# A change to a kernel

A Trainium2 kernel in raw Bass. Each change is traced through the code before it is run; then its result is given, and at the end why.

## The inputs

From the reference program:

~~~python
D_MODEL = 1024
BATCH = 1
SEQ = 256
DEPTH = 2
N_MEM = 256
EPS = 1e-6
NEG = -1e30
NSA_HEAD_DIM = 64
NSA_HEADS = (D_MODEL // 2) // NSA_HEAD_DIM
NSA_KV_GROUPS = 2
NSA_Q_WIDTH = NSA_HEADS * NSA_HEAD_DIM
NSA_KV_WIDTH = NSA_KV_GROUPS * NSA_HEAD_DIM
L_CMP = 32
D_CMP = 16
CMP_HIDDEN = 2 * NSA_HEAD_DIM
L_SLC = 64
N_SLC_SEL = 16
WINDOW = 512
Q_BLOCK = 128
FORCE_BONUS = 1.0e3
SGU_WIDTH = D_MODEL // 4
SGU_GROUPS = 4
SGU_CHUNK = 128
POOL_WIDTH = D_MODEL // 4
POOL_WINDOWS = (2, 4, 8, 16)
N_BRANCH = 3
IN_SPLITS = (NSA_Q_WIDTH, 6 * NSA_KV_WIDTH, 3 * NSA_HEADS, 2 * SGU_WIDTH, POOL_WIDTH, N_BRANCH * D_MODEL)
IN_WIDTH = NSA_Q_WIDTH + 6 * NSA_KV_WIDTH + 3 * NSA_HEADS + 2 * SGU_WIDTH + POOL_WIDTH + N_BRANCH * D_MODEL
XA_HEADS = 4
XA_HEAD_DIM = 128
XA_WIDTH = XA_HEADS * XA_HEAD_DIM
PEER_HEADS = 8
PEER_KEYS = 128
PEER_EXPERTS = PEER_KEYS * PEER_KEYS
PEER_QDIM = 128
PEER_TOPK = 16
PEER_BLOCK = 128
kernel_name = "hybrid_nsa_sgu_pool_peer_block"
~~~

The reference program's inputs, by name, type and shape:

~~~text
x: float32 [1, 256, 1024]
mem: float32 [1, 256, 1024]
mix_norm: float32 [2, 1024]
w_in: float32 [2, 1024, 5144]
nsa_q_norm: float32 [2, 64]
nsa_k_norm: float32 [2, 3, 64]
cmp_pe: float32 [2, 2, 32, 64]
cmp_w1: float32 [2, 2, 32, 64, 128]
cmp_w2: float32 [2, 2, 128, 64]
sgu_ln_g: float32 [2, 256]
sgu_ln_b: float32 [2, 256]
sgu_w: float32 [2, 4, 128, 128]
sgu_b: float32 [2, 4, 128]
pool_w: float32 [2, 4, 64, 64]
pool_scale: float32 [2, 256]
lift_a: float32 [2, 512, 1024]
lift_b: float32 [2, 256, 1024]
lift_c: float32 [2, 256, 1024]
w_out: float32 [2, 1024, 1024]
xa_norm: float32 [2, 1024]
mem_norm: float32 [2, 1024]
xa_wq: float32 [2, 1024, 512]
xa_wk: float32 [2, 1024, 512]
xa_wv: float32 [2, 1024, 512]
xa_q_norm: float32 [2, 128]
xa_k_norm: float32 [2, 128]
xa_wo: float32 [2, 512, 1024]
ffn_norm: float32 [2, 1024]
peer_wq: float32 [2, 1024, 1024]
peer_keys1: float32 [2, 128, 64]
peer_keys2: float32 [2, 128, 64]
peer_u: float32 [2, 16384, 1024]
peer_v: float32 [2, 16384, 1024]
~~~

## The kernel

This version passes the check below. Parts that the changes do not touch are left out, as marked.

~~~python
from contextlib import ExitStack
import numpy as np
import concourse.bass as bass
from concourse import mybir
F32 = mybir.dt.float32
F32R = mybir.dt.float32r
BF16 = mybir.dt.bfloat16
U32 = mybir.dt.uint32
ALU = mybir.AluOpType
ACT = mybir.ActivationFunctionType
AX = mybir.AxisListType
P = 128
DEPTH, D, S, MEM = 2, 1024, 256, 256
EPS, NEG = 1e-6, -1e30
HEADS, DK, KVG = 8, 64, 2
PAIRS = HEADS // 2
L_CMP, D_CMP, CMP_HID = 32, 16, 128
N_CMP = (S - L_CMP) // D_CMP + 1
NP_ = 16
SGU_W, SGU_G, POOL_W = 256, 4, 256
WINDOWS = (2, 4, 8, 16)
XH, XD = 4, 128
PH, KEYS, TOPK = 8, 128, 16
EXPERTS = KEYS * KEYS
T = S // P
KD = D // P
COL = 512
LOWEST = -3.0e38
PER_CHUNK = 4
SLOTS = 4
RAW = 2
HELD = RAW * PER_CHUNK
BLOCKS = (["mem_k", "mem_v", "z_q", "z_kv0", "z_kv1", "z_sgu"] + [f"z_m{i}" for i in range(6)]
          + ["lift_a0", "lift_b0", "lift_c0", "lift_a1", "lift_b1", "lift_c1"]
          + ["out0", "out1", "xq", "xo0", "xo1", "pq0", "pq1"])
DEPTH_OF = {"lift_a": 4, "lift_b": 2, "lift_c": 2, "xo": 4}
def pieces_of(block):
    return DEPTH_OF.get(block.rstrip("01"), KD)
FIRST = {}
_n = 0
for _b in BLOCKS:
    FIRST[_b] = _n
    _n += pieces_of(_b)
PROJ = _n
U_PIECES = V_PIECES = KEYS * 2
PIECES = PROJ + U_PIECES + V_PIECES
CHUNKS = PIECES // PER_CHUNK
LAST = {b: FIRST[b] + pieces_of(b) for b in BLOCKS}
PARITY = {b: i % 2 for i, b in enumerate(BLOCKS)}
assert PROJ % (2 * PER_CHUNK) == 0
USES = [(f"mem_T{i}", i) for i in range(4)] + [(f"mix_T{i}", i) for i in range(4)]
USES += [("mk_T0", 0), ("mk_T1", 1), ("zg", 2), ("raw_T0", 0), ("raw_T1", 1), ("kn_T0", 2), ("kn_T1", 3),
         ("q_T0", 0), ("q_T1", 1), ("hid", 2), ("pool_d0", 0), ("pool_d1", 1), ("cmp_k", 2), ("cmp_v", 3),
         ("mixed", 0), ("pool_y", 1), ("kc_T", 2), ("cmp_s", 3)]
UNITS = [(t, br, j) for t in range(T) for br in range(2) for j in range(PAIRS)]
USES += [("s0", 0), ("s1", 1)]
for _u in range(len(UNITS)):
    USES += [(f"p_T{_u}", 2)]
    if _u + 2 < len(UNITS):
        USES += [(f"s{_u + 2}", _u % 2)]
    if _u % PAIRS == 0:
        USES += [(f"o{_u // PAIRS}", 3)]
USES += [("pc_T", 0), ("oc0", 1), ("oc1", 2), ("br_T0", 3), ("br_T1", 0), ("br_T2", 1)]
USES += [(f"mg_T{i}", i) for i in range(4)] + [(f"xa_T{i}", i) for i in range(4)]
USES += [("xq_T0", 0), ("xq_T1", 1)]
XUNITS = [(t, j) for t in range(T) for j in range(XH // 2)]
USES += [("xs0", 0), ("xs1", 1)]
for _u in range(len(XUNITS)):
    USES += [(f"xp_T{_u}", 2)]
    if _u + 2 < len(XUNITS):
        USES += [(f"xs{_u + 2}", _u % 2)]
    if _u % 2 == 0:
        USES += [(f"xo_{_u // 2}", 3)]
USES += [("xo_T0", 0), ("xo_T1", 1)]
USES += [(f"ff_T{i}", i) for i in range(4)] + [(f"pq_T{i}", i) for i in range(4)]
USES += [(f"ps0_{i}", i) for i in range(4)] + [(f"ps1_{i}", i) for i in range(4)]
USES += [("slot_T0", 0), ("slot_T1", 1)]
G_TOK = 4
G_STEPS = S // G_TOK
HALF = KEYS // 2
assert G_STEPS == HALF
C_MIX, C_XA, C_FFN, C_MEM = 0, 8, 16, 24
C_QN, C_KN, C_XQN, C_XKN, C_PSC, C_SB, C_END = 32, 33, 36, 37, 38, 40, 44
K_ID, K_IO, K_CM, K_CN, K_C1, K_BM, K_I16 = 0, 128, 256, 512, 544, 576, 584
K_END = K_I16 + 16
OWN = [("memx", T * D), ("xn", T * D), ("mk", T * 512), ("mv", T * 512), ("mkT", XH * MEM), ("zkv", T * 768),
       ("zp", T * POOL_W), ("gates", T * 3072), ("ng", T * 24), ("knd", T * 512), ("KV2", 4 * S), ("blk", 2 * 16 * 32),
       ("w1", 4096), ("w2", 128), ("pe", 32), ("kTm", 2 * 4 * S), ("qT", PAIRS * S), ("ob", T * SGU_W),
       ("vn", T * SGU_W), ("sgw", 512), ("pw", 512), ("keys", 256), ("lnrow", 512), ("zgw", 192), ("tril", 128),
       ("pm", 1536), ("tmp", T * 512), ("cmp", 1024)]
REUSE = {"zq": ("memx", 0), "sg": ("memx", 1024), "rawd": ("mk", 0), "dT": ("mk", 0), "o": ("knd", 0),
         "junk": ("kTm", 0), "merged": ("w1", 0), "xo": ("gates", 4096), "pq": ("gates", 0), "pqT": ("gates", 2048),
         "sring": ("KV2", 0), "pT": ("blk", 0), "yT": ("vn", 0), "vblk": ("lnrow", 0)}
OFF = {}
_o = 0
for _name, _size in OWN:
    OFF[_name] = _o
    _o += _size
for _name, (_first, _in) in REUSE.items():
    OFF[_name] = OFF[_first] + _in
BIG = KEYS * S
assert _o <= BIG, _o
class Signal:
    def __init__(self, sem, per, primed=0):
        self.sem, self.per, self.primed, self.sent = sem, per, primed, 0
    def value(self, layer, k):
        return layer * self.per + (k + self.primed)
def stream_slot(n):
    return n % SLOTS
def trunk(nc, x, mem, stream, cols, parb, parr, lnrow, zgw, consts, pm, tril, out):
    ctx = ExitStack()
    with ctx:
        def sb(name, shape, dt=F32):
            return ctx.enter_context(nc.sbuf_tensor(name, shape, dt))
        def sem(name):
            return ctx.enter_context(nc.semaphore(name))
        raw = sb("raw", [P, RAW, PER_CHUNK, COL])
        w_hi = sb("w_hi", [P, SLOTS, COL], F32R)
        w_lo = sb("w_lo", [P, SLOTS, COL], F32R)
        X = sb("X", [P, T, D])
        h_hi = sb("h_hi", [P, KD, S], F32R)
        h_lo = sb("h_lo", [P, KD, S], F32R)
        big = sb("big", [P, BIG])
        eg = sb("eg", [P, 2, 2, S], F32R)
        cst = sb("cst", [P, K_END])
        col = sb("col", [P, C_END])
        zg_hi = sb("zg_hi", [P, KD, 24], F32R)
        zg_lo = sb("zg_lo", [P, KD, 24], F32R)
        zeros = sb("zeros", [P, 128], BF16)
        rout = sb("rout", [P, 2048])
        topv = sb("topv", [P, PH * 2 * 16])
        topi = sb("topi", [P, PH * 2 * 16], U32)
        topf = sb("topf", [P, PH * 2 * 16])
        cv = sb("cv", [P, T, PH, TOPK])
        ab = sb("ab", [P, 2, T, PH, TOPK])
        st = sb("st", [P, 96])
        def region(name, size, *dims):
            v = big[:, OFF[name]:OFF[name] + size]
            if not dims:
                return v
            names = "abcde"[:len(dims)]
            return v.rearrange(f"p ({' '.join(names)}) -> p {' '.join(names)}", **dict(zip(names[1:], dims[1:])))
        memx, xn, junk = (region(n, T * D, T, D) for n in ("memx", "xn", "junk"))
        mk, mv, zq, sg, ot, xo, tmp = (region(n, T * 512, T, 512) for n in ("mk", "mv", "zq", "sg", "o", "xo", "tmp"))
        mkT = region("mkT", XH * MEM, XH, MEM)
        zkv = region("zkv", T * 768, T, 6, 128)
        zp = region("zp", T * POOL_W, T, POOL_W)
        gates = region("gates", T * 3072, T, 3072)
        ng = region("ng", T * 24, T, 24)
        rawd = region("rawd", T * 512, T, 4, 2, DK)
        knd = region("knd", T * 512, T, 2, KVG, 2, DK)
        KV2 = region("KV2", 4 * S, 4, S)
        blk = region("blk", 1024, 2, 16, 2, 16)
        w1 = region("w1", 4096, 2, 16, 128)
        w2 = region("w2", 128, 2, DK)
        pe = region("pe", 32, 2, 16)
        kTm = region("kTm", 2 * 4 * S, 2, KVG, 2, S)
        qT = region("qT", PAIRS * S, PAIRS, S)
        sring = region("sring", 1024, 2, 2, 256)
        pT = region("pT", 1024, 2, 4, 128)
        vblk = region("vblk", 512)
        ob, vn = (region(n, T * SGU_W, T, SGU_W) for n in ("ob", "vn"))
        dT = region("dT", T * 512, T, 4, P)
        yT = region("yT", 512, 2, S)
        sgw = region("sgw", 512, SGU_G, P)
        pw = region("pw", 512, 4, P)
        keys = region("keys", 256)
        lnr = region("lnrow", 512)
        zgr = region("zgw", 192, KD, 24)
        trl = region("tril", 128)
        pmx = region("pm", 1536, 3, 4, P)
        merged = region("merged", T * D, T, D)
        pq = region("pq", T * D, T, D)
        pqT = region("pqT", PH * S, PH, S)
        cm = big[:, OFF["cmp"]:OFF["cmp"] + 1024]
        hidT = cm[:, 0:64].rearrange("p (c g n) -> p c g n", c=2, g=2)
        hid_rep = cm[:, 64:192].rearrange("p (g r n) -> p g r n", g=2, r=4)
        kcs = cm[:, 192:256]
        kcq = cm[:, 256:320]
        kcd = cm[:, 320:448].rearrange("p (a d) -> p a d", a=2)
        KcB = cm[:, 448:512].rearrange("p (g h n) -> p g h n", g=2, h=2)
        sc = cm[:, 512:768].rearrange("p (t h n) -> p t h n", t=2, h=8)
        pcT = cm[:, 768:1024].rearrange("p (t s) -> p t s", t=2)
        xqt, xqT = zq, region("qT", XH * S, XH, S)
        experts = big[:, :].rearrange("p (a t) -> p a t", t=S)
        ident = cst[:, K_ID:K_ID + P]
        iota = cst[:, K_IO:K_IO + P]
        cmask = cst[:, K_CM:K_CM + 256]
        cneg = cst[:, K_CN:K_CN + 32].rearrange("p (t n) -> p t n", t=2)
        cone = cst[:, K_C1:K_C1 + 32].rearrange("p (t n) -> p t n", t=2)
        bmask = cst[:, K_BM:K_BM + 8]
        iota16 = cst[:, K_I16:K_I16 + 16]
        rs = rout[:, :].rearrange("p (h f k) -> p h f k", h=PH, f=2)
        cand = rout[:, :].rearrange("p (h i j) -> p h i j", h=PH, i=TOPK)
# ... lines 195 to 213 left out
        acc = ctx.enter_context(nc.psum_tensor("acc", [P, 4, COL], F32))
        aux = ctx.enter_context(nc.psum_tensor("aux", [P, 4, COL], F32))
        chunk_in = [sem(f"chunk_in{r}") for r in range(RAW)]
        hi_ready = sem("hi_ready")
        lo_ready = sem("lo_ready")
        used = sem("used")
        PER = dict(
            layer_free=1,
# ... lines 222 to 231 left out
            cv_ready=1, w_exp=1, w_ready=1,
            u_out=KEYS, hot_ready=4 * S, g_full=2 * G_STEPS, g_out=2 * G_STEPS,
            eg_hi=KEYS, eg_ready=KEYS, v_out=1,
            acc_free0=sum(v == 0 for v in PARITY.values()), acc_free1=sum(v == 1 for v in PARITY.values()))
        PRIMED = dict(layer_free=1, u_out=4, g_out=2, acc_free0=1, acc_free1=1)
        sig = {n: Signal(sem(n), per, PRIMED.get(n, 0)) for n, per in PER.items()}
# ... lines 238 to 251 left out
        def bank(name):
            return aux[:, turn[name][0], :]
        class Engine:
            def __init__(self, eng, layer, own=None):
                self.e, self.layer, self.own, self.n = eng, layer, own, 0
            def wait(self, name, k=None):
                s = sig[name]
                self.e.wait_ge(s.sem, s.value(self.layer, s.per if k is None else k))
            def wait_filled(self, use):
                b, j = turn[use]
                self.e.wait_ge(filled[b].sem, filled[b].value(self.layer, j + 1))
            def wait_drained(self, use):
                b, j = turn[use]
                self.e.wait_ge(drained[b].sem, drained[b].value(self.layer, j + 1))
            def wait_bank_free(self, use):
                b, j = turn[use]
                self.e.wait_ge(drained[b].sem, drained[b].value(self.layer, j))
            def wait_block(self, block):
                i = BLOCKS.index(block)
                s = sig[f"acc_free{i % 2}"]
                self.e.wait_ge(s.sem, s.value(self.layer, i // 2 + 1))
            def wait_pieces(self, n):
                self.e.wait_ge(used, self.layer * PIECES + (SLOTS + n))
            def settle(self):
                self.e.sem_inc(settled, 1)
            def step(self, ins, name=None, drains=None, block=None):
                if drains is not None:
                    b, j = turn[drains]
                    ins.then_inc(drained[b].sem, 1)
                    drained[b].sent += 1
                    self.wait_drained(drains)
                elif block is not None:
                    s = sig[f"acc_free{BLOCKS.index(block) % 2}"]
                    ins.then_inc(s.sem, 1)
                    s.sent += 1
                    self.wait_block(block)
                elif name is not None:
                    s = sig[name]
                    ins.then_inc(s.sem, 1)
                    s.sent += 1
                    self.e.wait_ge(s.sem, s.value(self.layer, s.sent))
                else:
                    self.n += 1
                    ins.then_inc(self.own, 1)
                    self.e.wait_ge(self.own, self.n)
        block = ctx.enter_context(nc.Block())
        @block.sync
        def _(sp):
            sp.dma_start(X[:], x.rearrange("(t p) d -> p t d", p=P)).then_inc(x_in, 16)
            with sp.Fori(0, DEPTH * CHUNKS // RAW) as i:
                for r in range(RAW):
                    sp.wait_ge(lo_ready, i * (RAW * PER_CHUNK) + (r + 1) * PER_CHUNK)
                    sp.dma_start(raw[:, r], stream[bass.ds(i * RAW + r, 1)].rearrange(
                        "o p (k c) -> p (o k) c", c=COL)).then_inc(chunk_in[r], 16)
            sp.wait_ge(sig["layer_free"].sem, 1 + DEPTH)
            sp.dma_start(out.rearrange("(t p) d -> p t d", p=P), X[:]).then_inc(out_done, 16)
            sp.wait_ge(out_done, 16)
        @block.gpsimd
        def _(pool):
            pool.sem_inc(lo_ready, HELD)
            with pool.Fori(0, DEPTH * PIECES // (RAW * PER_CHUNK)) as i:
                for k in range(RAW * PER_CHUNK):
                    pool.wait_ge(hi_ready, i * (RAW * PER_CHUNK) + (k + 1))
                    pool.wait_ge(used, i * (RAW * PER_CHUNK) + (k + 1))
                    nc.gpsimd.tensor_tensor(w_lo[:, k % SLOTS, :], raw[:, k // PER_CHUNK, k % PER_CHUNK, :],
                                            w_hi[:, k % SLOTS, :].bitcast(F32), ALU.subtract).then_inc(lo_ready, 1)
        @block.scalar
        def _(act):
            act.dma_start(cst[:], consts).then_inc(const_in, 16)
            with act.Fori(0, DEPTH) as layer:
                a = Engine(act, layer, act_step)
                done = [0]
                PER_TURN = RAW * PER_CHUNK
                TURNS = CHUNKS // RAW * 16
                def hi_piece(k, turn_value, free_value):
                    act.wait_ge(chunk_in[(k // PER_CHUNK) % RAW], turn_value)
                    act.wait_ge(used, free_value)
                    nc.scalar.activation(w_hi[:, k % SLOTS, :], raw[:, (k // PER_CHUNK) % RAW, k % PER_CHUNK, :],
                                         ACT.Copy).then_inc(hi_ready, 1)
                def hi(n):
                    for _ in range(n):
                        k = done[0]
                        hi_piece(k, layer * TURNS + (k // PER_TURN + 1) * 16, layer * PIECES + (k + 1))
                        done[0] += 1
                        for m in range(6):
                            if done[0] == LAST[f"z_m{m}"] + SLOTS:
                                read_gates(m)
                def read_gates(m):
                    b = f"z_m{m}"
                    a.wait_pieces(LAST[b])
                    for t in range(T):
                        a.step(nc.scalar.activation(gates[:, t, m * COL:(m + 1) * COL], acc[:, PARITY[b] * 2 + t, :],
                                                    ACT.Sigmoid), block=b if t == T - 1 else None)
                def hi_T(name, k0, nk, gain=None):
                    a.wait_filled(name)
                    src = bank(name).rearrange("p (k t) -> p k t", t=S)
                    for k in range(nk):
                        scale = 1.0 if gain is None else col[:, gain + k:gain + k + 1]
                        a.step(nc.scalar.activation(h_hi[:, k0 + k, :], src[:, k, :], ACT.Copy, scale=scale),
                               "hi_T" if k == nk - 1 else None)
                def squares(srcs, first):
                    for n, src in enumerate(srcs):
                        a.step(nc.scalar.activation(junk[:, n % 2, :], src, ACT.Square,
                                                    accum_out=ssx[:, first + n:first + n + 1]),
                               "x_sq" if n == len(srcs) - 1 else None)
                def root(v, mean, done_name, k=1):
                    a.wait(mean, k)
                    a.step(nc.scalar.activation(v, v, ACT.Sqrt), done_name)
                hi(SLOTS)
                a.wait("layer_free", 0)
                for dst, src in ((col[:], cols), (memx, None)):
                    src = mem.rearrange("(t p) d -> p t d", p=P) if src is None else \
                        src[bass.ds(layer, 1)].rearrange("o p c -> p (o c)")
                    act.dma_start(dst, src).then_inc(sig["mem_in"].sem, 16)
                for name, size, src in (("w1", 4256, parb), ("sgw", 1280, parr), ("zgw", 192, zgw)):
                    act.dma_start(big[:, OFF[name]:OFF[name] + size],
                                  src[bass.ds(layer, 1)].rearrange("o p c -> p (o c)")).then_inc(sig["params"].sem, 16)
                act.dma_start(lnr, lnrow[bass.ds(layer, 1)].broadcast_to((P, 512))).then_inc(sig["params"].sem, 16)
                act.dma_start(trl, tril).then_inc(sig["params"].sem, 16)
                act.dma_start(big[:, OFF["pm"]:OFF["pm"] + 1536], pm).then_inc(sig["params"].sem, 16)
                a.wait("mem_in")
                squares([memx[:, 0, :], memx[:, 1, :], X[:, 0, :], X[:, 1, :]], 0)
                root(ssx, "x_mean", "x_sqrt", 1)
                for i in range(4):
                    hi_T(f"mem_T{i}", 2 * i, 2, C_MEM + 2 * i)
                hi(16)
                for i in range(4):
                    hi_T(f"mix_T{i}", 2 * i, 2, C_MIX + 2 * i)
                root(ssh[:, 0:8], "mk_mean", "mk_sqrt")
                hi(32)
                root(ssh, "qk_mean", "qk_sqrt")
                a.wait_pieces(LAST["z_sgu"])
                for t in range(T):
                    a.step(nc.scalar.activation(sg[:, t, :], acc[:, PARITY["z_sgu"] * 2 + t, :], ACT.Gelu_apprx_tanh),
                           block="z_sgu" if t == T - 1 else None)
                a.wait_filled("zg")
                a.step(nc.scalar.activation(ng, bank("zg")[:, 0:48].rearrange("p (t c) -> p t c", t=T), ACT.Sigmoid),
                       drains="zg")
                root(mvr[:, :, 1], "ln_mean", "ln_sqrt")
                hi(6)
                a.wait_filled("hid")
                a.step(nc.scalar.activation(hidT[:, :, :, 0:N_CMP], bank("hid")[:, 0:64].rearrange(
                    "p (c g n) -> p c g n", c=2, g=2)[:, :, :, 0:N_CMP], ACT.Gelu_apprx_tanh), drains="hid")
                hi(3)
                a.wait("kc_mean")
                a.step(nc.scalar.activation(ssk[0:32], ssk[0:32], ACT.Sqrt), "kc_sqrt")
                hi(7)
                a.wait("cs_ready")
                a.step(nc.scalar.activation(sc, sc, ACT.Exp), "cs_exp")
                for u, (t, br, j) in enumerate(UNITS):
                    w = P * (t + 1)
                    a.wait("s_ready", u + 1)
                    for h in range(2):
                        a.step(nc.scalar.activation(sring[:, u % 2, h, 0:w], sring[:, u % 2, h, 0:w], ACT.Exp,
                                                    bias=nmx[:, u % 2, h:h + 1],
                                                    accum_out=sums[:, (t * 2 + br) % 2, 2 * j + h:2 * j + h + 1]),
                               "p_exp" if h == 1 else None)
                    hi(2)
                for i in range(3):
                    hi_T(f"br_T{i}", 2 * i, 2)
                for k in range(2):
                    a.step(nc.scalar.activation(h_hi[:, 6 + k, :], yT[:, k, :], ACT.Copy), "hi_T" if k else None)
                hi(16)
                for i in range(4):
                    hi_T(f"mg_T{i}", 2 * i, 2)
                hi(16)
                a.wait_block("out1")
                squares([X[:, 0, :], X[:, 1, :]], 2)
                root(ssx[:, 2:4], "x_mean", "x_sqrt", 2)
                for i in range(4):
                    hi_T(f"xa_T{i}", 2 * i, 2, C_XA + 2 * i)
                hi(8)
                root(ssh[:, 0:8], "xq_mean", "xq_sqrt")
                for u, (t, j) in enumerate(XUNITS):
                    a.wait("xs_ready", u + 1)
                    for h in range(2):
                        a.step(nc.scalar.activation(sring[:, u % 2, h, :], bank(f"xs{u}")[:, h * MEM:(h + 1) * MEM],
                                                    ACT.Exp, scale=XD ** -0.5, bias=nmx[:, u % 2, h:h + 1],
                                                    accum_out=sums[:, t, 2 * j + h:2 * j + h + 1]),
                               **(dict(drains=f"xs{u}") if h else {}))
                for i in range(2):
                    hi_T(f"xo_T{i}", 2 * i, 2)
                hi(8)
                a.wait_block("xo1")
                squares([X[:, 0, :], X[:, 1, :]], 2)
                root(ssx[:, 2:4], "x_mean", "x_sqrt", 3)
                for i in range(4):
                    hi_T(f"ff_T{i}", 2 * i, 2, C_FFN + 2 * i)
                hi(16)
                assert done[0] == PROJ + SLOTS
                for half in range(2):
                    with act.Fori(0, HALF // 4) as i:
                        for r in range(8):
                            k = PROJ + SLOTS + half * HALF * 2 + r
                            hi_piece(k, layer * TURNS + i * 16 + (k // PER_TURN + 1) * 16,
                                     layer * PIECES + i * 8 + (k + 1))
                            if r % 2:
                                q = r // 2
                                act.wait_ge(used, layer * PIECES + i * 8 + (k + 1))
                                nc.scalar.activation(
                                    experts[:, bass.ds(i * 4 + (half * HALF + q), 1), :].rearrange("p o t -> p (o t)"),
                                    acc[:, q, 0:S], ACT.Gelu_apprx_tanh).then_inc(sig["u_out"].sem, 1)
                    if half == 0:
                        a.wait("cv_ready")
                        a.step(nc.scalar.activation(slot_w, slot_w, ACT.Exp), "w_exp")
                sig["u_out"].sent += KEYS
                with act.Fori(0, V_PIECES // 8 - 1) as i:
                    for r in range(8):
                        k = PROJ + U_PIECES + SLOTS + r
                        hi_piece(k, layer * TURNS + i * 16 + (k // PER_TURN + 1) * 16,
                                 layer * PIECES + i * 8 + (k + 1))
                done[0] = PIECES - SLOTS
                hi(SLOTS)
                a.settle()
                act.sem_clear(act_step)
        @block.tensor
        def _(pe_):
            pe_.sem_inc(used, SLOTS)
            pe_.wait_ge(const_in, 16)
            with pe_.Fori(0, DEPTH) as layer:
                e = Engine(pe_, layer)
                done = [0]
                hcount = [0]
                def fill(ins, use):
                    b, _ = turn[use]
                    ins.then_inc(filled[b].sem, 1)
                    filled[b].sent += 1
                def transposes(use, sources, waited=False):
                    if not waited:
                        e.wait_bank_free(use)
                    at = 0
                    for src in sources:
                        rows = src.shape[0]
                        ins = pe_.transpose(bank(use)[:, at:at + rows], src, ident[0:rows, 0:rows])
                        at += rows
                    fill(ins, use)
                def rows_T(uses, src):
                    for i, use in enumerate(uses):
                        transposes(use, [src[:, t, k * P:(k + 1) * P] for k in (2 * i, 2 * i + 1) for t in range(T)])
                piece_block = [(b, k, LAST[b] - FIRST[b]) for b in BLOCKS for k in range(pieces_of(b))]
                rows_of = {"lift_b": 4, "lift_c": 6}
                def take(n):
                    for _ in range(n):
                        b, k, depth = piece_block[done[0]]
                        if k == 0:
                            i = BLOCKS.index(b)
                            s = sig[f"acc_free{i % 2}"]
                            pe_.wait_ge(s.sem, s.value(layer, i // 2))
                        pe_.wait_ge(lo_ready, layer * PIECES + (HELD + done[0] + 1))
                        slot = done[0] % SLOTS
                        kt = rows_of.get(b.rstrip("01"), 0) + k
                        for t in range(T):
                            dst = acc[:, PARITY[b] * 2 + t, :]
                            ts = slice(t * P, (t + 1) * P)
                            pe_.matmul(dst, h_hi[:, kt, ts], w_hi[:, slot, :], start=(k == 0), stop=False)
                            pe_.matmul(dst, h_hi[:, kt, ts], w_lo[:, slot, :], start=False, stop=False)
                            ins = pe_.matmul(dst, h_lo[:, kt, ts], w_hi[:, slot, :], start=False, stop=(k == depth - 1))
                        ins.then_inc(used, 1)
                        done[0] += 1
                def rows_ready():
                    hcount[0] += 1
                    e.wait("h_ready", hcount[0])
                e.wait("layer_free", 0)
# ... lines 515 to 528 left out
                for t in range(T):
                    for k in range(KD):
                        ts = slice(t * P, (t + 1) * P)
                        dst = bank("zg")[:, t * 24:(t + 1) * 24]
                        pe_.matmul(dst, h_hi[:, k, ts], zg_hi[:, k, :], start=(k == 0), stop=False)
# ... lines 534 to 555 left out
                for t in range(T):
                    use = f"pool_d{t}"
                    e.wait_bank_free(use)
                    for g in range(4):
                        dst = bank(use)[0:DK, g * P:(g + 1) * P]
                        chans = slice(g * DK, (g + 1) * DK)
                        ins = pe_.matmul(dst, zp[:, t, chans], pmx[:, t, g, :], start=True, stop=(t == 0))
                        if t:
# ... lines 564 to 607 left out
                def scores(u):
                    t, br, j = UNITS[u]
                    w = P * (t + 1)
                    e.wait_bank_free(f"s{u}")
                    fill(pe_.matmul(bank(f"s{u}")[:, 0:2 * w], qT[:, j, t * P:(t + 1) * P], kTm[:, br, j // 2, :, 0:w],
                                    start=True, stop=True), f"s{u}")
# ... lines 614 to 658 left out
                def xscores(u):
                    t, j = XUNITS[u]
                    e.wait_bank_free(f"xs{u}")
                    for h in range(2):
                        ins = pe_.matmul(bank(f"xs{u}")[:, h * MEM:(h + 1) * MEM], xqT[:, 2 * j + h, t * P:(t + 1) * P],
                                         mkT[:, 2 * j + h, :], start=True, stop=True)
                    fill(ins, f"xs{u}")
# ... lines 666 to 698 left out
                for t in range(T):
                    for i in range(4):
# ... lines 701 to 705 left out
                        fill(ins, use)
                def weights_step(i, s, half):
                    pe_.wait_ge(sig["g_out"].sem, layer * (2 * G_STEPS) + i * 4 + (half * G_STEPS + s + 1))
                    pe_.wait_ge(sig["hot_ready"].sem, layer * (4 * S) + i * (8 * G_TOK)
                                + (half * 2 * S + 2 * G_TOK * (s + 1)))
                    for r in range(G_TOK):
                        ins = pe_.matmul(aux[:, s % 2, r * HALF:(r + 1) * HALF], hots[:, s % 2, r, 0:P],
                                         hots[:, s % 2, r, P:P + HALF], start=True, stop=True)
                    ins.then_inc(sig["g_full"].sem, 1)
                for half in range(2):
                    if half:
                        e.wait("w_ready")
                        transposes("slot_T0", [ab[:, w, t, :, :] for w in range(2) for t in range(T)])
# ... lines 719 to 721 left out
                        e.settle()
                    with pe_.Fori(0, HALF // 4) as i:
                        for r in range(8):
                            q, kh = r // 2, r % 2
                            if kh == 0:
                                if half:
                                    weights_step(i, q, 0)
                                pe_.wait_ge(sig["u_out"].sem, layer * KEYS + i * 4 + (half * HALF + q + 1))
                            pe_.wait_ge(lo_ready, layer * PIECES + i * 8 + (HELD + PROJ + half * 2 * HALF + r + 1))
                            for k in range(4):
                                kt = kh * 4 + k
                                wh = w_hi[:, r % SLOTS, k * P:(k + 1) * P]
                                pe_.matmul(acc[:, q, 0:S], wh, h_hi[:, kt, :], start=(kt == 0), stop=False)
                                pe_.matmul(acc[:, q, 0:S], wh, h_lo[:, kt, :], start=False, stop=False)
                                ins = pe_.matmul(acc[:, q, 0:S], w_lo[:, r % SLOTS, k * P:(k + 1) * P], h_hi[:, kt, :],
                                                 start=False, stop=(kt == KD - 1))
                            ins.then_inc(used, 1)
                pe_.wait_ge(zero_set, 1)
                pe_.wait_ge(sig["u_out"].sem, layer * KEYS + (KEYS + 4))
                for q in range(4):
                    pe_.matmul(acc[:, q, :], zeros[:], zeros[:, 0:1].broadcast_to((P, COL)), start=True, stop=False)
                for half in range(2):
                    with pe_.Fori(0, HALF // 4) as i:
                        for r in range(8):
                            q, dh = r // 2, r % 2
                            if dh == 0:
                                if half == 0:
                                    weights_step(i, q, 1)
                                pe_.wait_ge(sig["eg_ready"].sem, layer * KEYS + i * 4 + (half * HALF + q + 1))
                            pe_.wait_ge(lo_ready, layer * PIECES + i * 8
                                        + (HELD + PROJ + U_PIECES + half * 2 * HALF + r + 1))
                            slot = r % SLOTS
                            for t in range(T):
                                ts = slice(t * P, (t + 1) * P)
                                dst = acc[:, 2 * t + dh, :]
                                pe_.matmul(dst, eg[:, q % 2, 0, ts], w_hi[:, slot, :], start=False, stop=False)
                                pe_.matmul(dst, eg[:, q % 2, 0, ts], w_lo[:, slot, :], start=False, stop=False)
                                ins = pe_.matmul(dst, eg[:, q % 2, 1, ts], w_hi[:, slot, :], start=False, stop=False)
                            ins.then_inc(used, 1)
                for q in range(4):
                    ins = pe_.matmul(acc[:, q, :], zeros[:], zeros[:, 0:1].broadcast_to((P, COL)), start=False, stop=True)
                ins.then_inc(sig["v_out"].sem, 1)
        @block.vector
        def _(dve):
            V = nc.vector
# ... lines 767 to 774 left out
            dve.sem_inc(sig["layer_free"].sem, 1)
            with dve.Fori(0, DEPTH) as layer:
                d = Engine(dve, layer, dve_step)
                hiT = [0]
                x_n = [0]
                def stt(o, i0, s, i1, op0, op1):
                    return V.scalar_tensor_tensor(out=o, in0=i0, scalar=s, in1=i1, op0=op0, op1=op1)
                def lo_T(name, k0, nk, gain=None, src=None, last=False):
# ... lines 783 to 786 left out
                    for k in range(nk):
                        dst, hi = h_lo[:, k0 + k, :], h_hi[:, k0 + k, :].bitcast(F32)
                        if gain is None:
                            ins = V.tensor_tensor(dst, src[:, k, :], hi, ALU.subtract)
                        else:
                            ins = stt(dst, src[:, k, :], col[:, gain + k:gain + k + 1], hi, ALU.mult, ALU.subtract)
                        if k == nk - 1 and name is not None:
                            d.step(ins, drains=name)
                        else:
# ... lines 796 to 799 left out
                def mean(v, n, name):
                    d.step(V.tensor_scalar(v, v, 1.0 / n, EPS, ALU.mult, ALU.add), name)
                def rows_norm(v, src, dst, name):
                    for t in range(T):
                        d.step(V.tensor_scalar(dst[:, t, :], src[:, t, :], v[:, t:t + 1], None, ALU.mult),
                               name if t == T - 1 else None)
                def read_block(b, dsts):
                    d.wait_pieces(LAST[b])
                    n = len(dsts)
                    for i, (t, c0, c1, dst) in enumerate(dsts):
                        d.step(V.tensor_copy(dst, acc[:, PARITY[b] * 2 + t, c0:c1]), block=b if i == n - 1 else None)
                d.wait("x_sq", 1)
                mean(ssx, D, "x_mean")
# ... lines 813 to 887 left out
                for br in range(2):
# ... lines 889 to 891 left out
                    for h in range(2):
                        ps = slice(h * DK, (h + 1) * DK)
                        ins = V.tensor_scalar(kTm[ps, br, :, h, :], v[ps], col[ps, C_KN + 1 + br:C_KN + 2 + br], None, ALU.mult)
                        if h:
# ... lines 896 to 936 left out
                for t in range(T):
                    for g in range(SGU_G):
                        cs = slice(g * 64, (g + 1) * 64)
                        at = t * SGU_W + g * 64
                        ins = stt(ob[:, t, cs], bank("mixed")[:, at:at + 64], col[:, C_SB + g:C_SB + g + 1], sg[:, t, cs],
# ... lines 942 to 958 left out
                for h in range(2):
                    ps = slice(h * DK, (h + 1) * DK)
                    ins = V.tensor_scalar(KcB[ps, :, h, 0:N_CMP], kct[ps, :, 0:N_CMP], col[ps, C_KN:C_KN + 1], None, ALU.mult)
                    if h:
# ... lines 963 to 977 left out
                def unit_scores(u):
                    t, br, j = UNITS[u]
                    w = P * (t + 1)
                    use = f"s{u}"
                    mask = (cmask[:, P:2 * P] if t == 0 else cmask).unsqueeze(1).broadcast_to((P, 2, w))
                    d.wait_filled(use)
                    d.step(stt(sring[:, u % 2, :, 0:w], bank(use)[:, 0:2 * w].rearrange("p (h s) -> p h s", h=2), DK ** -0.5,
                               mask, ALU.mult, ALU.add), drains=use)
                    d.step(V.tensor_reduce(nmx[:, u % 2, :], sring[:, u % 2, :, 0:w], AX.X, ALU.max, negate=True), "s_ready")
                def combine(use, t, k, weights, first, done=None):
                    d.step(V.reciprocal(coef, weights))
                    d.step(V.tensor_tensor(coef, coef, ng[:, t, k:24:3], ALU.mult))
                    d.wait_filled(use)
                    dst = (ot if first else tmp)[:, t, :].rearrange("p (h c) -> p h c", h=8)
                    d.step(V.tensor_tensor(dst, bank(use).rearrange("p (h c) -> p h c", h=8),
                                           coef.unsqueeze(2).broadcast_to((P, 8, DK)), ALU.mult), drains=use)
                    if not first:
                        d.step(V.tensor_tensor(ot[:, t, :], ot[:, t, :], tmp[:, t, :], ALU.add), done)
                unit_scores(0)
                unit_scores(1)
# ... lines 998 to 1020 left out
                for n in range(2):
                    cs = slice(n * COL, (n + 1) * COL)
                    for i, b in enumerate((f"lift_a{n}", f"lift_b{n}", f"lift_c{n}")):
                        d.wait_pieces(LAST[b])
                        gs = slice(i * D + n * COL, i * D + (n + 1) * COL)
                        for t in range(T):
                            dst = merged[:, t, cs] if i == 0 else tmp[:, t, :]
                            d.step(V.tensor_tensor(dst, acc[:, PARITY[b] * 2 + t, :], gates[:, t, gs], ALU.mult),
                                   block=b if t else None)
                        if i:
# ... lines 1031 to 1034 left out
                def add_block(b, n):
                    d.wait_pieces(LAST[b])
                    for t in range(T):
                        v = X[:, t, n * COL:(n + 1) * COL]
                        d.step(V.tensor_tensor(v, v, acc[:, PARITY[b] * 2 + t, :], ALU.add), block=b if t else None)
                def x_norm(k, tag, gain):
                    d.wait("x_sq", k)
                    mean(ssx[:, 2:4], D, "x_mean")
                    d.wait("x_sqrt", k)
                    d.step(V.reciprocal(ssx[:, 2:4], ssx[:, 2:4]))
                    rows_norm(ssx[:, 2:4], X, xn, "xn_ready")
                    for i in range(4):
                        lo_T(f"{tag}_T{i}", 2 * i, 2, gain + 2 * i, last=i == 3)
# ... lines 1048 to 1063 left out
                def x_scores(u):
                    d.wait_filled(f"xs{u}")
                    m = nmx[:, u % 2, :]
                    d.step(V.tensor_reduce(m, bank(f"xs{u}").rearrange("p (h m) -> p h m", h=2), AX.X, ALU.max, negate=True))
                    d.step(V.tensor_scalar(m, m, XD ** -0.5, None, ALU.mult), "xs_ready")
# ... lines 1069 to 1146 left out
                d.step(V.tensor_copy(slot_w, bank("slot_T1")[:, 0:S]), drains="slot_T1")
                def one_hots(i, s, half):
                    for r in range(G_TOK):
                        t = i * (4 * G_TOK) + (s * G_TOK + r)
                        one = lambda v: v[:, bass.ds(t, 1)]
                        V.tensor_scalar(hots[:, s % 2, r, 0:P], iota, one(slot_b), None,
                                        ALU.is_equal).then_inc(sig["hot_ready"].sem, 1)
                        V.tensor_scalar(hots[:, s % 2, r, P:P + HALF], iota[:, half * HALF:(half + 1) * HALF],
                                        one(slot_a), one(slot_w), ALU.is_equal, ALU.mult).then_inc(sig["hot_ready"].sem, 1)
                def weigh(i, s, half):
                    dve.wait_ge(sig["g_full"].sem, layer * (2 * G_STEPS) + i * 4 + (half * G_STEPS + s + 1))
                    v = experts[:, half * HALF:(half + 1) * HALF, bass.ds(i * (4 * G_TOK) + s * G_TOK, G_TOK)]
                    v = v.rearrange("p a t -> p t a")
                    V.tensor_tensor(v, v, aux[:, s % 2, 0:G_TOK * HALF].rearrange("p (t a) -> p t a", t=G_TOK),
                                    ALU.mult).then_inc(sig["g_out"].sem, 1)
                def weighted(i, q):
                    src = experts[:, bass.ds(i * 4 + q, 1), :].rearrange("p o t -> p (o t)")
                    dve.wait_ge(used, layer * PIECES + i * 8 + (SLOTS + PROJ + U_PIECES + 2 * (q - 1)))
                    V.tensor_copy(eg[:, q % 2, 0, :], src).then_inc(sig["eg_hi"].sem, 1)
                    dve.wait_ge(sig["eg_hi"].sem, layer * KEYS + i * 4 + (q + 1))
                    V.tensor_tensor(eg[:, q % 2, 1, :], src, eg[:, q % 2, 0, :].bitcast(F32),
                                    ALU.subtract).then_inc(sig["eg_ready"].sem, 1)
                d.wait("u_out", HALF)
                one_hots(0, 0, 0)
                with dve.Fori(0, G_STEPS // 4 - 1) as i:
                    for q in range(4):
                        one_hots(i, q + 1, 0)
                        weigh(i, q, 0)
                last = G_STEPS // 4 - 1
                for q in range(4):
                    if q < 3:
                        one_hots(last, q + 1, 0)
                    weigh(last, q, 0)
                d.wait("u_out", KEYS)
                d.wait("g_out", G_STEPS)
                one_hots(0, 0, 1)
                weighted(0, 0)
                with dve.Fori(0, G_STEPS // 4 - 1) as i:
                    for q in range(4):
                        weighted(i, q + 1)
# ... lines 1187 to 1196 left out
                d.settle()
                with dve.Fori(HALF // 4, KEYS // 4) as i:
                    for q in range(4):
                        weighted(i, q)
                d.wait("eg_ready")
                d.wait("v_out")
                for t in range(T):
                    d.step(V.tensor_tensor(X[:, t, :].rearrange("p (n c) -> p n c", n=2),
                                           X[:, t, :].rearrange("p (n c) -> p n c", n=2),
                                           acc[:, 2 * t:2 * t + 2, :], ALU.add), "layer_free" if t else None)
                d.settle()
                dve.sem_clear(dve_step)
# ... lines 1209 to 1212 left out
def constants():
    c = np.zeros((P, K_END), np.float32)
    r = np.arange(P)
    c[:, K_ID:K_ID + P] = np.eye(P)
# ... lines 1217 to 1223 left out
    c[:, K_BM:K_BM + HEADS] = (r[:, None] // NP_) == np.arange(HEADS)[None, :]
    c[:, K_I16:K_I16 + TOPK] = np.arange(TOPK)[None, :]
    tril = (r[:, None] <= r[None, :]).astype(np.float32)
    pm = np.zeros((3, len(WINDOWS), S // T, P), np.float32)
# ... lines 1228 to 1234 left out
def layouts(inp):
    def proj(w, n):
        return w[:, n * COL:(n + 1) * COL].reshape(-1, P, COL)
    stream = np.empty((DEPTH, PIECES, P, COL), np.float32)
    for l in range(DEPTH):
        w_in = inp["w_in"][l]
# ... lines 1241 to 1249 left out
        parts += [proj(inp["xa_wo"][l], n) for n in range(2)] + [proj(inp["peer_wq"][l], n) for n in range(2)]
        stream[l, :PROJ] = np.concatenate(parts)
        u = inp["peer_u"][l].reshape(KEYS, KEYS, 2, 4, P).transpose(0, 2, 4, 3, 1)
        stream[l, PROJ:PROJ + U_PIECES] = u.reshape(U_PIECES, P, COL)
        v = inp["peer_v"][l].reshape(KEYS, KEYS, 2, COL).transpose(0, 2, 1, 3)
        stream[l, PROJ + U_PIECES:] = v.reshape(V_PIECES, P, COL)
    stream = stream.reshape(DEPTH * CHUNKS, PER_CHUNK, P, COL).transpose(0, 2, 1, 3).reshape(DEPTH * CHUNKS, P, -1)
    cols = np.zeros((DEPTH, P, C_END), np.float32)
    for name, c in (("mix_norm", C_MIX), ("xa_norm", C_XA), ("ffn_norm", C_FFN), ("mem_norm", C_MEM)):
        cols[:, :, c:c + KD] = inp[name].reshape(DEPTH, KD, P).transpose(0, 2, 1)
    cols[:, :, C_QN] = np.tile(inp["nsa_q_norm"], (1, 2))
    cols[:, :, C_KN:C_KN + 3] = np.tile(inp["nsa_k_norm"], (1, 1, 2)).transpose(0, 2, 1)
# ... lines 1262 to 1281 left out
_INS = ["x", "mem", "stream", "cols", "parb", "parr", "lnrow", "zgw", "consts", "pm", "tril"]
def kernel(**inputs):
    import concourse.bacc as _bacc
    from concourse.bass_utils import run_bass_kernel_spmd as _run
    arrays = layouts({k: np.asarray(v) for k, v in inputs.items()})
    nc = _bacc.Bacc("TRN2", target_bir_lowering=False, num_devices=1)
    aps = {k: nc.dram_tensor(k + "_dram", arrays[k].shape, mybir.dt.float32, kind="ExternalInput").ap() for k in _INS}
    out = nc.dram_tensor("out_dram", (S, D), mybir.dt.float32, kind="ExternalOutput").ap()
    trunk(nc, out=out, **aps)
    r = _run(nc, [{k + "_dram": arrays[k] for k in _INS}], core_ids=[0])
    return r.results[0]["out_dram"].reshape(1, S, D)
~~~

## The check

Each version is built for the chip and then run in the instruction-level simulator with its race detector on. The run must end, and the outputs must be finite and agree with the reference within bounds. A version can fail by a data race, a semaphore race, a deadlock, NaN or inf, wrong values, a read of memory that it has not written, or a refusal by the build. The simulator fills memory that was never written with NaN and refuses most reads of bytes that still belong to an earlier tile. The race detector takes semaphore waits and drains, with what follows from them, as order. Queue order serves between TensorE's matmuls and transposes, except in the row-tile case below; on another engine it does not order a compute instruction's write after an earlier compute instruction's read, whatever the distance. It also counts as data races, when nothing orders them, two engines on one PSUM bank and 32-partition quadrant, reads included; two matmuls from different row tiles of one tiling mode into one bank and quadrant; and two Pool instructions in which different Q7 cores both read or both write the same 16 partitions, the cores being counted from each operand's start partition. A wait on an engine's compute instruction covers its earlier compute instructions. Most reads of SBUF or PSUM bytes last written under another tensor's name are refused, padding included.

## Change 1, to the kernel above

~~~diff
--- before.py
+++ after.py
@@ -82,7 +82,7 @@
 C_MIX, C_XA, C_FFN, C_MEM = 0, 8, 16, 24
 C_QN, C_KN, C_XQN, C_XKN, C_PSC, C_SB, C_END = 32, 33, 36, 37, 38, 40, 44
 K_ID, K_IO, K_CM, K_CN, K_C1, K_BM, K_I16 = 0, 128, 256, 512, 544, 576, 584
-K_END = K_I16 + 16
+K_END = K_I16 + 16 + 1
 OWN = [("memx", T * D), ("xn", T * D), ("mk", T * 512), ("mv", T * 512), ("mkT", XH * MEM), ("zkv", T * 768),
        ("zp", T * POOL_W), ("gates", T * 3072), ("ng", T * 24), ("knd", T * 512), ("KV2", 4 * S), ("blk", 2 * 16 * 32),
        ("w1", 4096), ("w2", 128), ("pe", 32), ("kTm", 2 * 4 * S), ("qT", PAIRS * S), ("ob", T * SGU_W),
@@ -134,6 +134,7 @@
         cv = sb("cv", [P, T, PH, TOPK])
         ab = sb("ab", [P, 2, T, PH, TOPK])
         st = sb("st", [P, 96])
+        tblw = cst[:, K_END - 1:K_END]
         def region(name, size, *dims):
             v = big[:, OFF[name]:OFF[name] + size]
             if not dims:
@@ -439,29 +440,31 @@
                     hi_T(f"ff_T{i}", 2 * i, 2, C_FFN + 2 * i)
                 hi(16)
                 assert done[0] == PROJ + SLOTS
+                hi(2)
                 for half in range(2):
+                    a.step(nc.scalar.activation(tblw, tblw, ACT.Gelu_apprx_tanh))
                     with act.Fori(0, HALF // 4) as i:
-                        for r in range(8):
-                            k = PROJ + SLOTS + half * HALF * 2 + r
-                            hi_piece(k, layer * TURNS + i * 16 + (k // PER_TURN + 1) * 16,
-                                     layer * PIECES + i * 8 + (k + 1))
-                            if r % 2:
-                                q = r // 2
-                                act.wait_ge(used, layer * PIECES + i * 8 + (k + 1))
-                                nc.scalar.activation(
-                                    experts[:, bass.ds(i * 4 + (half * HALF + q), 1), :].rearrange("p o t -> p (o t)"),
-                                    acc[:, q, 0:S], ACT.Gelu_apprx_tanh).then_inc(sig["u_out"].sem, 1)
+                        for q in range(4):
+                            act.wait_ge(used, layer * PIECES + i * 8 + (PROJ + SLOTS + 2 * (half * HALF + q + 1)))
+                            nc.scalar.activation(
+                                experts[:, bass.ds(i * 4 + (half * HALF + q), 1), :].rearrange("p o t -> p (o t)"),
+                                acc[:, q, 0:S], ACT.Gelu_apprx_tanh).then_inc(sig["u_out"].sem, 1)
+                            for r in range(2):
+                                k = done[0] + 2 * q + r
+                                hi_piece(k, layer * TURNS + i * 16 + (k // PER_TURN + 1) * 16,
+                                         layer * PIECES + i * 8 + (k + 1))
+                    done[0] += 2 * HALF
                     if half == 0:
                         a.wait("cv_ready")
                         a.step(nc.scalar.activation(slot_w, slot_w, ACT.Exp), "w_exp")
                 sig["u_out"].sent += KEYS
                 with act.Fori(0, V_PIECES // 8 - 1) as i:
                     for r in range(8):
-                        k = PROJ + U_PIECES + SLOTS + r
+                        k = done[0] + r
                         hi_piece(k, layer * TURNS + i * 16 + (k // PER_TURN + 1) * 16,
                                  layer * PIECES + i * 8 + (k + 1))
-                done[0] = PIECES - SLOTS
-                hi(SLOTS)
+                done[0] += V_PIECES - 8
+                hi(PIECES - done[0])
                 a.settle()
                 act.sem_clear(act_step)
         @block.tensor
~~~

### Trace

1. The diff, hunk by hunk.
 - `K_END = K_I16 + 16 + 1`: `cst` goes from 600 to 601 columns, and `consts` with it.
 - `tblw = cst[:, K_END - 1:K_END]`: a view of column 600, shape [128, 1], F32, SBUF.
 - `hi(2)` before the half loop: two stream pieces into `w_hi`, with waits on `chunk_in` and `used` and increments of `hi_ready`.
 - A Gelu `a.step` on `tblw` per half: `act_step`.
 - The U loop is rewritten: per `q`, first a Gelu of `acc[:, q, 0:S]` into `experts`, then two pieces; `done[0] += 2 * HALF` per half.
 - The V loop starts at `done[0] + r`; `done[0] += V_PIECES - 8`; the tail is `hi(PIECES - done[0])`.

2. Hunk 1, space and bytes. The printed `sb` allocations add up to: raw 16384, w_hi and w_lo 16384, X 8192, h_hi and h_lo 16384, big 131072, eg 4096, cst 2404, col 176, zg pair 1536, zeros 256, rout 8192, topv/topi/topf 3072, cv 1024, ab 2048, st 384. That is 211604 bytes. The usable space, as the Trainium skill puts it, is about 208 KiB. The margin is about 1,200 bytes on printed lines; lines 195 to 213 are left out, and growth is 4 bytes plus any padding. Nothing printed exceeds the limit.

3. Who writes column 600? `c = np.zeros((P, K_END), np.float32)` makes the host array 601 wide, and `act.dma_start(cst[:], consts).then_inc(const_in, 16)` loads all of it. The dtypes and shapes match. `iota16` is `K_I16:K_I16 + 16`, columns 584 to 599, so no printed view but `tblw` reads column 600. The value is 0 unless a hidden constants line writes there, and nobody consumes the result.

4. Is the first `tblw` read ordered after that DMA? ScalarE has no printed wait on `const_in`. TensorE does: `pe_.wait_ge(const_in, 16)` precedes its layer loop, and ScalarE's `hi_T` calls `a.wait_filled(name)` on TensorE fills made after it. By the first `tblw` activation many such waits have passed, so the load is ordered through them. Between successive `tblw` activations, `step` waits on `act_step` itself. Both steps stand outside the inner `Fori`, so `self.n` matches the increments per layer, and `act.sem_clear(act_step)` resets as before. ACTIVATE in place on an SBUF F32 column is legal.

5. Numbers for the stream. The blocks give 6×8 + 6×8 + 2×(4+2+2) + 16 + 8 + 8 + 16 = 160, so `PROJ` = 160. U holds pieces 160 to 415, 128 per half: half 0 consumes 160 to 287 and half 1 consumes 288 to 415. V holds 416 to 671; `PIECES` = 672. `used` starts at 4 and gains 1 per piece consumed. `hi_piece(k)` waits `used >= k + 1` (layer 0), that is, until piece k − 4, the former owner of its slot, is consumed.

6. `hi(2)`: `done[0]` is 164, so pieces 164 and 165 wait for `used` 165 and 166, meaning pieces 160 and 161 consumed. TensorE at `q = 0` of half 0 needs `u_out >= 1`, primed with 4, and `lo_ready` for 160 and 161, whose high parts were made earlier. The removed loop also began with 164 and 165 before any Gelu. No `LAST[f"z_m{m}"] + SLOTS` equals these counts, so `read_gates` is not called. `done[0]` becomes 166.

7. Half 0, first trip (i = 0). At q = 0: `PROJ + SLOTS + 2 * (half * HALF + q + 1)` = 166, key 0 complete in bank 0, then Gelu; pieces 166 and 167 wait for `used` 167 and 168. At q = 1: `used >= 168`, Gelu of bank 1; pieces 168 and 169. Slots 2, 3, 0, 1 and raw indices `k % PER_CHUNK` follow. `(k // PER_TURN + 1) * 16` gives 336 for 166, and 352 for 168, with `i * 16` for each eight pieces, so `chunk_in` is right. The sequence is 164, 165, Gelu 0, 166, 167, Gelu 1, the same as the removed loop's order.

8. Middle trip, i = 8, q = 0: Gelu 32 waits for `used >= 64 + 166 = 230`, and 4 + 160 + 66 = 230 fits key 32. Pieces 230 and 231 wait for 231 and 232, pieces 226 and 227 consumed, which are key 33's. TensorE reaches them since `u_out` is primed by 4. This holds.

9. Last trip of half 0, i = 15, q = 3. Gelu 63 waits for `used >= 120 + 172 = 292`: 4 + 288 consumed = 292, exactly the end of half 0. Then r = 0: k = 166 + 6 = 172, effective piece 292, with wait `i * 8 + (k + 1)` = 120 + 173 = 293. That needs 289 consumed pieces, so piece 288, the first of half 1.

10. Can TensorE consume piece 288 yet? Its code for half 1 opens with `e.wait("w_ready")`, then `transposes("slot_T0", ...)`, and only then the `Fori` that consumes 288. The question is who raises `w_ready`. On ScalarE, after the half 0 loop, come `a.wait("cv_ready")` and `a.step(nc.scalar.activation(slot_w, slot_w, ACT.Exp), "w_exp")`. The VectorE lines that wait for `w_exp` and raise `w_ready` are left out (1069 to 1146). The printed names and order show the Exp of the slot weights feeding `w_ready`: the Exp is in place on `slot_w`, and VectorE later overwrites `slot_w` from `bank("slot_T1")`, a use filled in half 1. So the Exp must come between.

11. Following that chain: ScalarE sits at `used >= 293` with `used` at 292. It never reaches the Exp, so `w_exp` is not raised; VectorE cannot give `w_ready`; TensorE stays at its wait and `used` remains 292. In the removed loop the last piece of half 0 was 164 + 127 = 291, waiting for `used >= 292`, which half 0 itself supplies. The two-piece lead from `hi(2)`, with pieces placed after the Gelu, moves pieces 292 and 293 across the half boundary ahead of the Exp. The cycle does not depend on timing.

12. Remaining places. Half 1 would cover 294 to 421; pieces 420 and 421 need V pieces 416 and 417 consumed, but Gelu 127 is issued before them, so `u_out` reaches its full count and `weighted` can proceed. V: `done[0]` = 422, 31 trips cover 422 to 669, then 670, and `hi(2)` ends at 672. Counts agree.

13. Ranking. The space, column 600 and the totals close. The certain fault is the wait for `used >= 293` at the end of half 0 in layer 0, on every schedule, before any output is stored. Its one inference is that `w_ready` follows `w_exp`, which the printed names and the reuse of `slot_w` support strongly. The forecast is that the run stops in a deadlock among ScalarE, VectorE and TensorE.

Verdict before the run: it deadlocks (chance of passing: 4 in 100).

### Result

The version deadlocked.

~~~text
DeadlockException: Deadlock detected!
simulate(): machine quiescent with 9 timeline(s) still parked — deadlock:
  Core 0: DVE waits for ACT, ACT waits for PE, PE waits for DVE.
  The program has branches, so an instruction said to be still to come may never run.
  Core 0: DVE is stuck at I-6600 (TensorReduce, kernel.py:1143): w_exp (Sem147) is 0 and must be >= 1. ACT I-1656 (Activation, kernel.py:459) would add 1, but comes 6 instructions after I-1647, where ACT is stuck.
  Core 0: ACT is stuck at I-1647 (Activation, kernel.py:330): used (Sem104) is 292 and must be >= 293. PE I-1903 (Matmult, kernel.py:511) adds 1 on each pass of its loop, and PE is stuck in that loop at I-4389; 191 more instructions would add to it.
  Core 0: PE is stuck at I-4389 (RegisterAlu, just before kernel.py:488): w_ready (Sem148) is 0 and must be >= 1. DVE I-6604 (TensorTensor, kernel.py:1145) would add 1, but comes 2 instructions after I-6600, where DVE is stuck.
  Core 0: SP is stuck at I-7404 (FusedRegOps, just before kernel.py:305): lo_ready (Sem103) is 300 and must be >= 304. PL I-99 (TensorTensor, kernel.py:317) adds 1 on each pass of its loop, and PL is stuck in that loop at I-118; 7 more instructions would add to it.
  Core 0: PL is stuck at I-118 (EventSemaphore, just before kernel.py:317): hi_ready
~~~

## Trying a fix

Steps 9 to 11 found this fault: ACT's `used` at 292 against 293 is piece 292's wait, PE lacks `w_ready`, and DVE lacks `w_exp`. PL's line is cut at `hi_ready`. Pieces 292 and 293, and the analogous half 1 pair, must follow their half's end.

~~~diff
--- before.py
+++ after.py
@@ -441,8 +441,8 @@
                 hi(16)
                 assert done[0] == PROJ + SLOTS
-                hi(2)
                 for half in range(2):
+                    hi(2)
                     a.step(nc.scalar.activation(tblw, tblw, ACT.Gelu_apprx_tanh))
-                    with act.Fori(0, HALF // 4) as i:
+                    def trip(i, leads):
                         for q in range(4):
                             act.wait_ge(used, layer * PIECES + i * 8 + (PROJ + SLOTS + 2 * (half * HALF + q + 1)))
@@ -450,9 +450,12 @@
                                 experts[:, bass.ds(i * 4 + (half * HALF + q), 1), :].rearrange("p o t -> p (o t)"),
                                 acc[:, q, 0:S], ACT.Gelu_apprx_tanh).then_inc(sig["u_out"].sem, 1)
-                            for r in range(2):
+                            for r in range(2 if q < leads else 0):
                                 k = done[0] + 2 * q + r
                                 hi_piece(k, layer * TURNS + i * 16 + (k // PER_TURN + 1) * 16,
                                          layer * PIECES + i * 8 + (k + 1))
-                    done[0] += 2 * HALF
+                    with act.Fori(0, HALF // 4 - 1) as i:
+                        trip(i, 4)
+                    trip(HALF // 4 - 1, 3)
+                    done[0] += 2 * HALF - 2
                     if half == 0:
                         a.wait("cv_ready")
~~~

Each half now makes 2 + 15 × 8 + 6 = 128 pieces. Half 0 ends with piece 291, whose wait for 292 it can meet, then Gelu 63 and the Exp; piece 292 comes after. Half 1 ends at 420, the V loop at 668, and `hi(4)` reaches 672. The risk is the unrolled last trip, where `i` is a Python integer; `bass.ds` already takes such offsets in `one_hots`. A fault hidden behind the deadlock, perhaps on `tblw`, is less likely. Chance of passing: 92 in 100.

The patched version passed the check.

The run confirms the cure: the version passed, though not on a chip. The issue of 292 and 293 ahead of the Exp is given up; the Gelu-first loop stays as written. Apart from the `tblw` step in each half, ScalarE's pieces, Gelus and Exp now come in the same order as before the change, and the `tblw` step of half 1 now follows pieces 292 and 293. "and the analogous half 1 pair, must follow their half's end" is too strong: 420 and 421 already came after Gelu 127 and wait for no later ScalarE signal, so that half needed no mending; one uniform loop serves both.

## Why change 1 failed

The rule is the code's own semaphore waits: an engine must not wait for a count that can only rise after a signal it sends later in its own program. Before the change, half 0 ended with piece 291, whose wait half 0's own 128 pieces satisfied, so the Exp was always reached.

A chip would hang too (not run): the Trainium skill's page on debugging hangs lists unsatisfiable semaphore waits as a cause of kernel hangs.

The trace in hindsight. The forecast of a deadlock was right. Step 9 decided it, with "effective piece 292" ahead of the half boundary; steps 10 and 11 closed the cycle.

Step 10 rested on left-out VectorE lines; the message of the failing version settles that inference, since it places the instruction that raises `w_ready` behind the one that waits for `w_exp`. Step 2's doubt about space is settled too: the program was built and ran.

Step 12's counts for half 1 and V were never reached in the failing version. The patched version splits them differently, with half 1 ending at 420 and V at 672, and passed.

To carry over. When a producer's loop is rotated so that each trip ends with the next trip's prefetch, check at each phase boundary whether any prefetched piece waits for a consumption that lies behind a handshake the same producer has yet to signal.
